# A change to a kernel

A Trainium2 kernel in Tile. Each change is traced through the code before it is run; then its result is given, and at the end why.

## The inputs

From the reference program:

~~~python
D_MODEL = 1024
BATCH = 1
SEQ = 128
DEPTH = 1
DEC_BATCH = 1
DEC_SEQ = 1024
PAST_LEN = 128
GRID_W = 64
EPS = 1e-6
D_SSD = 2 * D_MODEL
SSD_HEADDIM = 64
SSD_HEADS = D_SSD // SSD_HEADDIM
SSD_STATE = 128
SSD_GROUPS = 4
SSD_CONV = 3
SSD_CHUNK = 128
BC_W = SSD_GROUPS * SSD_STATE
CONV_CH = D_SSD + 2 * BC_W
D_SGU = D_MODEL
SGU_CHUNK = 128
SGU_GROUP_DIM = 128
SGU_GROUPS = D_SGU // SGU_GROUP_DIM
D_FF = 2816
FFN_CONV = 3
SPLIT_Z = D_SSD
SPLIT_XBC = SPLIT_Z + CONV_CH
SPLIT_DT = SPLIT_XBC + 2 * SSD_HEADS
SPLIT_U = SPLIT_DT + D_SGU
SPLIT_V = SPLIT_U + D_SGU
SPLIT_GA = SPLIT_V + D_MODEL
IN_COLS = SPLIT_GA + D_MODEL
kernel_name = "hybrid_ssd_sgu_convffn_flow_step"
_first_inputs = setup_inputs
_narrow_inputs = setup_inputs
~~~

The reference program's inputs, by name, type and shape:

~~~text
x_prompt: float32 [1, 128, 1024]
x_sample: float32 [1, 1024, 1024]
state_ssd_fwd: float32 [1, 1, 32, 64, 128]
state_ssd_bwd: float32 [1, 1, 32, 64, 128]
c: float32 [1, 1024]
c_ctx: float32 [1024]
w_mod: float32 [1, 1024, 6144]
b_mod: float32 [1, 6144]
norm_mix_pre: float32 [1, 1024]
norm_mix_post: float32 [1, 1024]
norm_ffn_pre: float32 [1, 1024]
norm_ffn_post: float32 [1, 1024]
w_in: float32 [1, 1024, 9280]
ssd_conv_w: float32 [1, 3, 3072]
ssd_conv_b: float32 [1, 3072]
ssd_a_log: float32 [1, 2, 32]
ssd_dt_bias: float32 [1, 2, 32]
ssd_d: float32 [1, 32]
ssd_norm: float32 [1, 2048]
sgu_norm_w: float32 [1, 1024]
sgu_norm_b: float32 [1, 1024]
sgu_w: float32 [1, 8, 128, 128]
sgu_b: float32 [1, 8, 128]
w_branch_ssd: float32 [1, 2048, 1024]
w_branch_sgu: float32 [1, 1024, 1024]
w_out: float32 [1, 1024, 1024]
ffn_w_up: float32 [1, 1024, 5632]
ffn_conv_w: float32 [1, 3, 3, 5632]
ffn_conv_b: float32 [1, 5632]
ffn_w_down: float32 [1, 2816, 1024]
~~~

## The kernel

This version passes the check below. Parts that the changes do not touch are left out, as marked.

~~~python
import concourse.bass as bass
import concourse.tile as tile
from concourse import mybir
F32 = mybir.dt.float32
F32R = mybir.dt.float32r
AF = mybir.ActivationFunctionType
ALU = mybir.AluOpType
AX = mybir.AxisListType
PSUM = bass.MemoryType.PSUM
DRAM = bass.MemoryType.DRAM
EPS = 1e-6
T = 1152
NL = 1024
NC = 9
NTB = 3
TB = 384
GW = T + 1
NFF = 22
P_G1, P_G2, P_BM, P_C = 0, 8, 16, 64
P_CW, P_CB, P_D, P_SN = 80, 152, 176, 192
P_DT, P_AL, P_LW, P_LB = 208, 209, 210, 218
P_PM, P_PF = 226, 234
NPAR = 242
P_FW, P_FB = 0, 396
MT_DT, MT_U, MT_B, MT_C, MT_X, MT_Z, MT_GA, MT_GB = 0, 1, 9, 13, 17, 33, 49, 57
NGATE = [1, 1, 1, 0, 1, 1, 1, 0, 1, 1, 1, 0, 1, 1, 1, 0, 0]
NACT = 4
NXM, NWM, GBUF = 4, 10, 7
LAG0 = 12
LASTK = 4
P_SCAN, P_HT, P_MOD, P_DECAY = 50, 100, 200, 200
def gcol(t):
    return t if t < NL else t + 1
def segs(t0, t1):
    out = []
    if t0 < NL:
        out.append((t0, min(t1, NL), 0))
    if t1 > NL:
        out.append((max(t0, NL), t1, 1))
    return out
class Weights:
    def __init__(self, nc, pool, plan, ahead_load=3):
        self.nc, self.pool, self.plan = nc, pool, plan
        self.raw, self.parts, self.room = {}, {}, {}
        self.nl = self.ns = self.nu = 0
        self.al = ahead_load
    def _load(self):
        src = self.plan[self.nl]
        w = self.pool.tile([128, 512], F32, tag="wr", name=f"wr{self.nl}", bufs=3)
        self.nc.sync.dma_start(w if len(src.shape) == 2 else w.rearrange("p (k m) -> p k m", m=src.shape[2]), src)
        self.raw[self.nl] = w
        self.nl += 1
    def _split(self):
        i = self.ns
        w = self.raw.pop(i)
        if i in self.room:
            hi, lo = self.room[i]()
        else:
            hi = self.pool.tile([128, 512], F32R, tag="wh", name=f"wh{i}", bufs=4)
            lo = self.pool.tile([128, 512], F32R, tag="wl", name=f"wl{i}", bufs=4)
        self.nc.scalar.copy(hi, w)
        self.nc.vector.tensor_tensor(lo, w, hi.bitcast(F32), op=ALU.subtract)
        self.parts[i] = (hi, lo)
        self.ns += 1
    def advance(self, n):
        for _ in range(n):
            if self.ns < len(self.plan):
                while self.nl <= self.ns:
                    self._load()
                self._split()
            while self.nl < min(self.ns + self.al, len(self.plan)):
                self._load()
    def take(self, n):
        out = []
        for _ in range(n):
            while self.ns <= self.nu:
                self.advance(1)
            out.append(self.parts.pop(self.nu))
            self.nu += 1
        return out
def body(tc, A, O):
    nc = tc.nc
    V, S, PE, SP, GP = nc.vector, nc.scalar, nc.tensor, nc.sync, nc.gpsimd
    RT = "right"
    def pool(name, bufs=1, **kw):
        if kw.get("space") != DRAM:
            kw["reuse_waits"] = "tile"
        cm = tc.tile_pool(name=name, bufs=bufs, **kw)
        return cm, cm.__enter__()
    def close(*cms):
        for cm in cms:
            cm.__exit__(None, None, None)
    dr_cm, dr = pool("dram", space=DRAM)
    c_cm, cp = pool("const")
    h_cm, hp = pool("hT")
    w_cm, wp = pool("w")
    acs_scr = dr.tile([16, 2, 2, NC, 128], F32, name="acs_scr")
    ysgu_scr = dr.tile([8, 128, T], F32, name="ysgu_scr")
    yssd_scr = dr.tile([16, 128, GW], F32, name="yssd_scr")
    ga_scr = dr.tile([8, 128, T], F32, name="ga_scr")
    gb_scr = dr.tile([8, 128, T], F32, name="gb_scr")
    x1_scr = dr.tile([NC, 128, 1024], F32, name="x1_scr")
    g_scr = dr.tile([NFF, 128, T], F32, name="g_scr")
    gate_scr = dr.tile([4, 1024], F32, name="gate_scr")
    par = cp.tile([128, NPAR], F32, name="par")
    SP.dma_start(par, A["par"])
    cst = cp.tile([128, 4, 128], F32, name="cst")
    SP.dma_start(cst, A["cst"])
    ident, Lo, Up, ones = (cst[:, i, :] for i in range(4))
    mhalf = cp.tile([128, 1], F32, name="mhalf")
    GP.memset(mhalf, -0.5)
    epst = cp.tile([128, 1], F32, name="epst")
    GP.memset(epst, EPS)
    ssq = cp.tile([128, T], F32, name="ssq")
    modc = cp.tile([128, 48, 2], F32, name="modc")
    gate_mts = [MT_GA + i for i in range(8)] + [MT_GB + i for i in range(8)]
    seq0 = [MT_DT, MT_B, MT_C, MT_X]
    rounds = []
    for q in range(17):
        r = []
        if q + 1 < 16:
            r.append(MT_X + q + 1)
# ... lines 123 to 131 left out
    def both(mts):
        return [A["w_in"][mt, :, 4 * i:4 * i + 4] for mt in mts for i in range(2)]
# ... lines 134 to 162 left out
    W = Weights(nc, wp, plan)
    def mod_load(tile_, b, chs=(0, 1)):
        hs = {}
        for ch in chs:
            for r in range(2):
                hs[ch, r] = tile_(f"wmod{b}{ch}{r}").rearrange("p (k m) -> p k m", k=4)
                SP.dma_start(hs[ch, r], A["w_mod"][b, ch, r])
        return hs
    class cond:
        pass
    def cond_cols(pool_):
        cond.cs = pool_.tile([128, 8, 32], F32, name="cs")
        V.memset(cond.cs, 0.0)
        S.activation(cond.cs[:, :, 0:2], par[:, P_C:P_C + 16].rearrange("p (k s) -> p k s", s=2), AF.Silu)
    def mod_block(tile_, ps, b, hs):
        chs = sorted({ch for ch, _ in hs})
        for i, ch in enumerate(chs):
            for r in range(2):
                for j in range(4):
                    PE.matmul(ps[32 * j:32 * j + 32, 256 * i:256 * i + 256], lhsT=cond.cs[:, 4 * r + j, :], rhs=hs[ch, r][:, j, :],
                              start=r == 0, stop=r == 1, tile_position=(0, 32 * j))
        n = 256 * len(chs)
        row = tile_(f"modrow{b}{chs[0]}")[:, :n]
        S.copy(row, ps[:, :n])
        return row, 4 * b + 2 * chs[0], n // 128
    def mod_cols(tile_, ps, pt, b, hs, goff=None):
        row, c0, n = mod_block(tile_, ps, b, hs)
        for i in range(n):
            PE.transpose(pt[:, 128 * i:128 * i + 128], row[:, 128 * i:128 * i + 128], ident)
        m = modc[:, c0:c0 + n, :]
        V.tensor_reduce(m, pt[:, :128 * n].rearrange("p (i j s) -> p i s j", i=n, j=4)[:, :, 0:2, :], axis=AX.X, op=ALU.add)
        V.tensor_tensor(m, m, par[:, P_BM + c0:P_BM + c0 + n].unsqueeze(2).to_broadcast([128, n, 2]), op=ALU.add)
        if goff is not None:
            o = goff + c0 % 8
            V.scalar_tensor_tensor(m, m, 1.0, par[:, o:o + n].unsqueeze(2).to_broadcast([128, n, 2]), op0=ALU.add, op1=ALU.mult)
    def mod_dot(wt, junk, cc, m):
        for s in range(2):
            V.scalar_tensor_tensor(junk if s == 0 else wt, wt, 1.0, cc[:, s, :], op0=ALU.mult, op1=ALU.mult,
                                   accum_out=modc[:, m, s:s + 1])
    def mod_finish(c0, w=None, one=0.0):
        m = modc[:, c0:c0 + 8, :]
        V.tensor_tensor(m, m, par[:, P_BM + c0:P_BM + c0 + 8].unsqueeze(2).to_broadcast([128, 8, 2]), op=ALU.add)
        if w is not None:
            V.scalar_tensor_tensor(m, m, one, par[:, w:w + 8].unsqueeze(2).to_broadcast([128, 8, 2]), op0=ALU.add, op1=ALU.mult)
    def mod_rows(ps, room, gi, c0):
        PE.transpose(ps[:16, :128], modc[:, c0:c0 + 8, :].rearrange("p k s -> p (k s)"), ident)
        row = room[:16, :128]
        S.copy(row, ps[:16, :128])
        for s in range(2):
            SP.dma_start(gate_scr[2 * gi + s:2 * gi + s + 1, :].rearrange("o (k m) -> (o k) m", m=128), row[s:16:2, :])
    hh = hp.tile([128, 8, T], F32R, tag="hh", name="hh")
    hl = hp.tile([128, 8, T], F32R, tag="hl", name="hl")
    def rstd(x, n):
        V.tensor_scalar(x, x, 1.0 / n, EPS, op0=ALU.mult, op1=ALU.add)
        GP.tensor_tensor(x, x, mhalf.to_broadcast([128, x.shape[1]]), op=ALU.pow)
    def queue_behind(later, earlier):
        tc.add_manual_dep(later.ins, earlier.ins.name,
                          mybir.DependencyInfo(mybir.DependencyClass.NoSync, mybir.DependencyReason.DATA), reason="order")
    def build_hT(f, ps, hh, hl, t0, xs, ks, seg_shift, seg_scale):
# ... lines 222 to 224 left out
        for j, k in enumerate(ks):
            for i, x in enumerate(xs):
                PE.transpose(pv[:, j, 128 * i:128 * i + 128], x[:, 128 * k:128 * k + 128], ident)
        for j, k in enumerate(ks):
            for a, b, s in segs(t0, t0 + n):
                S.activation(fv[:, j, a - t0:b - t0], pv[:, j, a - t0:b - t0], AF.Identity,
                             scale=modc[:, 8 * seg_scale + k, s:s + 1], bias=modc[:, 8 * seg_shift + k, s:s + 1])
        hi, lo = (h[:, ks[0]:ks[0] + nk, t0:t0 + n] for h in (hh, hl))
        V.tensor_copy(hi, fv)
        V.tensor_tensor(lo, fv, hi.bitcast(F32), op=ALU.subtract)
    def gemm_cm(ps, parts, kh, kl, cols, first=True, last=True):
        n = len(parts) * 4
        for k in range(n):
            wh, wl = (p.rearrange("p (k m) -> p k m", m=128)[:, k % 4, :] for p in parts[k // 4])
            xh, xl = kh[:, k, cols], kl[:, k, cols]
            PE.matmul(ps, lhsT=wh, rhs=xh, start=first and k == 0, stop=False)
            PE.matmul(ps, lhsT=wh, rhs=xl, start=False, stop=False)
            PE.matmul(ps, lhsT=wl, rhs=xh, start=False, stop=last and k == n - 1)
# ... lines 243 to 247 left out
    def tbank(name):
        return pt_.tile([128, 512], F32, tag="t", name=name)
    def gbank(name):
        return pg.tile([128, 512], F32, tag="g", name=name)
    sr_cm, spr = pool("ssdR", side=RT)
    pad = spr.tile([128, T + 3], F32, name="pad")
    V.memset(pad, 0.0)
    V.memset(ssq, 0.0)
    TD = 640
    xd = spr.tile([128, T], F32, tag="z", name="xd")[:, :TD]
# ... lines 258 to 260 left out
    rs = ap.tile([128, NC], F32, name="rs0")
    xt = [ap.tile([128, 1024], F32, tag="x", name=f"x{c}", bufs=9) for c in range(NC)]
    def mtile(name):
        if name.startswith("wmod"):
            return ap.tile([128, 1024], F32, tag="wmod", name=name, bufs=NWM)
        return ap.tile([128, 1024], F32, tag="modrow", name=name, bufs=1)
    def x_load(tb):
        for c in range(3 * tb, 3 * tb + 3):
            SP.dma_start(xt[c], A["x"][128 * c:128 * c + 128, :])
    def x_norm(tb):
        r = slice(3 * tb, 3 * tb + 3)
        for c in range(3 * tb, 3 * tb + 3):
            jk = ap.tile([128, 1024], F32, tag="xj", name=f"xj{c}", bufs=2)
            S.activation(jk, xt[c], AF.Square, accum_out=rs[:, c:c + 1])
        rstd(rs[:, r], 1024)
        for c in range(3 * tb, 3 * tb + 3):
            V.tensor_scalar(xt[c], xt[c], rs[:, c:c + 1], None, op0=ALU.mult)
    def hT0(tb, ks):
        for k in ks:
            f = ap.tile([128, TB], F32, tag="hf", name=f"hf{tb}{k}", bufs=2)
            build_hT(f, tbank(f"pht{tb}{k}"), hh, hl, TB * tb, xt[3 * tb:3 * tb + 3], [k], 0, 1)
    def pad_in(tb, ps):
        for t0, t1, s in segs(TB * tb, TB * tb + TB):
            S.copy(pad[:, gcol(t0) + 1:gcol(t0) + 1 + t1 - t0], ps[:, t0 - TB * tb:t1 - TB * tb])
    def quarter(tb, ps, part, kq):
        for k in (2 * kq, 2 * kq + 1):
            wh, wl = (p.rearrange("p (k m) -> p k m", m=128)[:, k % 4, :] for p in part)
            xh, xl = hh[:, k, TB * tb:TB * tb + TB], hl[:, k, TB * tb:TB * tb + TB]
            PE.matmul(ps, lhsT=wh, rhs=xh, start=k == 0, stop=False)
            PE.matmul(ps, lhsT=wh, rhs=xl, start=False, stop=False)
            PE.matmul(ps, lhsT=wl, rhs=xh, start=False, stop=k == 7)
    def mod_load0(kq):
        return {b: mod_load(mtile, b, (kq % 2,)) for b in (kq // 2, 2 + kq // 2)}
    def mod_cols0(kq, hs):
        for b in (kq // 2, 2 + kq // 2):
            bank = tbank(f"pm{b}{kq}")
            with tc.high_priority(offset=P_MOD):
                mod_cols(mtile, bank[:, :256], bank[:, 256:], b, hs[b], P_G1 if b >= 2 else None)
    mw = [None] * 4
    x_load(0)
    mw[0] = mod_load0(0)
    W.advance(2)
    x_load(1)
    mw[1] = mod_load0(1)
    x_load(2)
    mw[2] = mod_load0(2)
    mw[3] = mod_load0(3)
    pu = [[gbank(f"pu0{tb}")[:, :TB] for tb in range(NTB)],
          [p.tile([128, 512], F32, tag=t, name=f"pu1{t}")[:, :TB] for p, t in ((pyo, "yo"), (pyd, "yd"), (pst, "st"))]]
    parts = {}
    def start(kq, tbs):
        for tb in tbs:
            if kq == 0:
                x_norm(tb)
            with tc.high_priority(offset=P_HT):
                hT0(tb, (2 * kq, 2 * kq + 1))
            for i in range(2):
                quarter(tb, pu[i][tb], parts[kq // 2][i], kq)
            if kq == 3:
                for j in range(2):
                    lo, hi = max(TB * tb, TD * j), min(TB * tb + TB, (TD, T)[j])
                    if lo < hi:
                        r = slice(64 * j, 64 * j + 64)
                        S.activation(xd[r, lo - TD * j:hi - TD * j], pu[0][tb][r, lo - TB * tb:hi - TB * tb],
                                     AF.Identity, bias=par[r, P_DT:P_DT + 1])
                pad_in(tb, pu[1][tb])
    mod_cols0(0, mw[0])
    parts[0] = W.take(2)
    start(0, (0, 1))
    mod_cols0(1, mw[1])
    start(1, (0, 1))
    start(0, (2,))
    start(1, (2,))
    W.advance(2)
    parts[1] = W.take(2)
    mod_cols0(2, mw[2])
    mod_cols0(3, mw[3])
    start(2, range(3))
    W.advance(2)
    start(3, range(3))
    close(a_cm)
    def inproj(sink):
        parts = W.take(2)
        for tb in range(NTB):
            ps = gbank("gps")[:, :TB]
            gemm_cm(ps, parts, hh, hl, slice(TB * tb, TB * tb + TB))
            W.advance(1 if tb else 0)
            sink(tb, ps)
            yield
    pending = []
    def run_unit(u, step=None):
        gen, tails = u
        for _ in gen:
            if pending:
                pending.pop(0)()
            if step:
                step()
        while pending:
            pending.pop(0)()
        pending.extend(tails)
    k_cm, kp = pool("tok")
    nb = kp.tile([128, NC, 64], F32, name="nb")
    wst = kp.tile([128, NC, 64], F32, name="wst")
    cdk = kp.tile([128, 8, 2, 32], F32, name="cdk")
    sb_cm, spb = pool("ssdB")
    u_cm, up = pool("dt")
    lndt = up.tile([128, NC, 64], F32, name="lndt")
    def softplus():
        e = up.tile([128, TD], F32, tag="dte", name="dte")
        s2 = up.tile([128, TD], F32, name="dts2")
        pl = up.tile([128, TD], F32, name="dtp")
        S.activation(e, xd, AF.Abs)
        S.activation(e, e, AF.Exp, scale=-1.0)
        V.tensor_scalar(pl, e, 2.0, None, op0=ALU.add)
        V.reciprocal(pl, pl)
        V.tensor_tensor(e, e, pl, op=ALU.mult)
        S.activation(s2, e, AF.Square)
        V.tensor_scalar(pl, s2, 1.0 / 17, None, op0=ALU.mult)
        for n in range(7, 0, -1):
            V.scalar_tensor_tensor(pl, pl, 1.0 / (2 * n + 1), s2, op0=ALU.add, op1=ALU.mult)
        V.scalar_tensor_tensor(pl, pl, 1.0, e, op0=ALU.add, op1=ALU.mult)
        V.tensor_scalar(xd, xd, 0.0, None, op0=ALU.max)
        V.scalar_tensor_tensor(xd, pl, 2.0, xd, op0=ALU.mult, op1=ALU.add)
        acol = up.tile([128, 1], F32, name="acol")
        S.activation(acol, par[:, P_AL:P_AL + 1], AF.Exp)
        V.tensor_scalar(acol, acol, -1.0, None, op0=ALU.mult)
        V.tensor_scalar(xa, xd, acol, None, op0=ALU.mult)
    xa = up.tile([128, TD], F32, name="xa")
    dtt = up.tile([128, NC, 64], F32, name="dtt")
    adt = up.tile([128, NC, 64], F32, name="adt")
    acst = up.tile([128, NC, 64], F32, name="acst")
    tot = up.tile([128, NC, 64], F32, name="tot")
    def decays():
        for src, dst in ((xd, dtt), (xa, adt)):
            ps = tbank("pdt")
            for i in range(4):
                PE.transpose(ps[:, 128 * i:128 * i + 128], src[:, 128 * i:128 * i + 128], ident)
            pv = ps.rearrange("p (c m) -> p c m", m=128)
            S.copy(dst[:, 0:4, :], pv[:, :, 0:64])
            V.tensor_copy(dst[:, 5:9, :], pv[:, :, 64:128])
        ps = tbank("pdt4")
        for j, src in enumerate((xd, xa)):
            PE.transpose(ps[:, 128 * j:128 * j + 128], src[:, 512:640], ident)
        for j, dst in enumerate((dtt, adt)):
            V.tensor_copy(dst[:, 4, :], ps[:, 128 * j:128 * j + 64])
        for d in range(2):
            a_d = adt[:, :, 32 * d:32 * d + 32]
            for lhs, dst in (((Lo, Up)[d], acst), (ones, tot)):
                pv = tbank(f"pacs{d}")[:, :288].rearrange("p (c h) -> p c h", h=32)
                PE.matmul(pv, lhsT=lhs, rhs=a_d, start=True, stop=True)
                V.tensor_copy(dst[:, :, 32 * d:32 * d + 32], pv)
        rows = up.tile([64, NC, 128], F32, name="rows")
        for b in range(3):
            ps = tbank(f"prow{b}")
            for i in range(3):
                PE.transpose(ps[:64, 128 * i:128 * i + 128], acst[:, 3 * b + i, :], ident)
            V.tensor_copy(rows[:, 3 * b:3 * b + 3, :], ps[:64, :384].rearrange("p (c m) -> p c m", m=128))
        for d in range(2):
            for h in range(2):
                SP.dma_start(acs_scr[:, d, h], rows[32 * d + h:32 * d + 32:2, :, :])
        V.tensor_scalar(lndt, dtt, 1e-18, None, op0=ALU.max)
        S.activation(lndt, lndt, AF.Ln)
        V.tensor_tensor(nb, lndt, acst, op=ALU.subtract)
        V.tensor_tensor(wst, tot, acst, op=ALU.subtract)
        S.activation(wst, wst, AF.Exp)
        V.tensor_tensor(wst, wst, dtt, op=ALU.mult)
        S.activation(cdk[:, :, 0, :], tot[:, 0:8, 0:32], AF.Exp)
        for k in range(8):
            S.activation(cdk[:, k, 1, :], tot[:, 7 - k, 32:64], AF.Exp)
    groups, xq = {}, {}
    def silu(x, room=None):
        t = pad[:, 1:1 + x.shape[1]] if room is None else room
        S.activation(t, x, AF.Tanh)
        V.scalar_tensor_tensor(x, t, 1.0, x, op0=ALU.add, op1=ALU.mult)
        if room is None:
            GP.memset(pad[:, NL + 1:NL + 2], 0.0)
    V.tensor_scalar(par[:, P_CW:P_CB + 24], par[:, P_CW:P_CB + 24], 0.5, None, op0=ALU.mult)
    def conv_gen(dst, cch, inp=True):
        if inp:
            yield from inproj(pad_in)
        w = [par[:, P_CW + 24 * i + cch:P_CW + 24 * i + cch + 1] for i in range(3)]
        S.activation(dst, pad[:, 1:1 + GW], AF.Identity, scale=w[1], bias=par[:, P_CB + cch:P_CB + cch + 1])
        V.scalar_tensor_tensor(dst, pad[:, 0:GW], w[0], dst, op0=ALU.mult, op1=ALU.add)
        V.scalar_tensor_tensor(dst, pad[:, 2:2 + GW], w[2], dst, op0=ALU.mult, op1=ALU.add)
        silu(dst, None if inp else up.tile([128, GW], F32, name="tanh0"))
    def to_tok(src, dst, nm, b):
        ps = tbank(f"pt{nm}{b}")
        for i in range(3):
            o = gcol(384 * b + 128 * i)
            PE.transpose(ps[:, 128 * i:128 * i + 128], src[:, o:o + 128], ident)
        S.copy(dst[:, 3 * b:3 * b + 3, :], ps[:, :384].rearrange("p (c m) -> p c m", m=128))
    class spa:
        pass
    def b_unit(g, inp=True):
        BT = spb.tile([128, GW], F32, tag="BT", name=f"BT{g}")
        Bt = spb.tile([128, NC, 128], F32, tag="Btok", name=f"Btok{g}")
        groups[g] = [BT, Bt]
        return conv_gen(BT, 16 + g, inp), [lambda b=b: to_tok(BT, Bt, f"B{g}", b) for b in range(3)]
    def c_unit(g):
        CT = spb.tile([128, GW], F32, tag="CT", name=f"CT{g}", bufs=2)
        def cb(b):
            if b == 0:
                groups[g] += [CT, spa.p.tile([128, 2, NC, 128], F32, tag="CB", name=f"CB{g}")]
            BT, _, _, CB = groups[g]
            pv = tbank(f"pcb{g}{b}")[:, :384].rearrange("p (c i) -> p c i", i=128)
            for i in range(3):
                o = gcol(384 * b + 128 * i)
                PE.matmul(pv[:, i, :], lhsT=BT[:, o:o + 128], rhs=CT[:, o:o + 128], start=True, stop=True)
            for d in range(2):
                V.tensor_tensor(CB[:, d, 3 * b:3 * b + 3, :], pv, (Lo, Up)[d].unsqueeze(1).to_broadcast([128, 3, 128]), op=ALU.mult)
        return conv_gen(CT, 20 + g), [lambda b=b: cb(b) for b in range(3)]
    def x_unit(q):
        X = spb.tile([128, GW], F32, tag="X", name=f"X{q}", bufs=3)
        def tok(b):
            if b == 0:
                xq[q] = (X, spa.p.tile([128, NC, 128], F32, tag="Xtok", name=f"Xtok{q}", bufs=2))
            to_tok(X, xq[q][1], f"X{q}", b)
        return conv_gen(X, q), [lambda b=b: tok(b) for b in range(3)]
    def z_unit(q):
        X = xq[q][0]
        def gen():
            zt = spr.tile([128, T], F32, tag="z", name=f"z{q}")
            def sink(tb, ps):
                S.activation(zt[:, TB * tb:TB * tb + TB], ps, AF.Copy, scale=0.5)
            yield from inproj(sink)
            silu(zt)
            for t0, t1, s in segs(0, T):
                xs = X[:, gcol(t0):gcol(t0) + t1 - t0]
                V.tensor_tensor(xs, xs, zt[:, t0:t1], op=ALU.mult)
                S.activation(zt[:, t0:t1], xs, AF.Square)
            V.tensor_tensor(ssq, ssq, zt, op=ALU.add)
            S.activation(X, X, AF.Copy, scale=par[:, P_SN + q:P_SN + q + 1])
            SP.dma_start(yssd_scr[q], X)
        return gen(), []
    class gtp:
        pass
    def gate_unit(dst):
        def sink(tb, ps):
            o = gtp.p.tile([128, TB], F32, tag="gt", name="gt", bufs=gtp.bufs)
            S.copy(o, ps)
            SP.dma_start(dst[:, TB * tb:TB * tb + TB], o)
        return inproj(sink), []
    def unit_of(mt):
        if mt >= MT_GB:
            return gate_unit(gb_scr[mt - MT_GB])
        if mt >= MT_GA:
            return gate_unit(ga_scr[mt - MT_GA])
        if mt >= MT_Z:
            return z_unit(mt - MT_Z)
        if mt >= MT_X:
            return x_unit(mt - MT_X)
        if mt >= MT_C:
            return c_unit(mt - MT_C)
        return b_unit(mt - MT_B)
    def cc_of(s):
        return [2 * s, 2 * s + 1] if s < 4 else [8]
    Rt, EPt, Ht = {}, {}, {}
    def ssd_loads(q, s):
        cc = cc_of(s)
        n = len(cc)
        R = spa.p.tile([128, 2, 2, 2, 128], F32, tag="R", name=f"R{q}{s}", bufs=3)
        if n == 2:
            SP.dma_start(R.rearrange("p d h c i -> p (d h) (c i)"),
                         acs_scr[q, :, :, cc[0]:cc[0] + 2].rearrange("d h c i -> (d h) (c i)").unsqueeze(0).to_broadcast([128, 4, 256]))
        else:
            SP.dma_start(R[:, :, :, 0, :].rearrange("p d h i -> p (d h) i"),
                         acs_scr[q, :, :, cc[0]].rearrange("d h i -> (d h) i").unsqueeze(0).to_broadcast([128, 4, 128]))
        Rt[q, s] = R
        if s < 4:
            E = spa.p.tile([128, 2, 2, 128], F32, tag="EP", name=f"EP{q}{s}", bufs=2)
            for h in range(2):
                SP.dma_start(E[64 * h:64 * h + 64].rearrange("p d c i -> p d (c i)"),
                             acs_scr[q, :, h, cc[0]:cc[0] + 2].rearrange("d c i -> d (c i)").unsqueeze(0).to_broadcast([64, 2, 256]))
            EPt[q, s] = E
        if s == 4:
            H = spa.p.tile([128, 8, 2, 128], F32, tag="H", name=f"H{q}", bufs=2)
            SP.dma_start(H[:, 0], A["h0"][q])
            Ht[q] = H
    def ssd(q):
        g = q // 4
        _, Bt, CT, CB = groups[g]
        X, Xt = xq[q]
        Dc = par[:, P_D + q:P_D + q + 1]
        def mstage(s):
            cc = cc_of(s)
            n = len(cc)
            R = Rt[q, s]
            for d in range(2):
                for h in range(2):
                    col = 32 * d + 2 * q + h
                    for i, c in enumerate(cc):
                        r = R[:, d, h, i, :]
                        if 4 * d + 2 * h + i < NACT:
                            S.activation(r, r, AF.Identity, bias=nb[:, c, col:col + 1])
                        else:
                            V.tensor_scalar(r, r, nb[:, c, col:col + 1], 60.0, op0=ALU.add, op1=ALU.min)
            Rv = R.rearrange("p d h c i -> p (d h) c i")[:, :, :n]
            if NACT:
                V.tensor_scalar(Rv[:, :NACT // 2], Rv[:, :NACT // 2], 60.0, None, op0=ALU.min)
            S.activation(Rv, Rv, AF.Exp)
            if s < 4:
                S.activation(EPt[q, s], EPt[q, s], AF.Exp)
            for d in range(2):
                if n == 2:
                    r = R[:, d].rearrange("p h c i -> p h (c i)")
                    cb = CB[:, d, cc[0]:cc[0] + 2, :].rearrange("p c i -> p (c i)").unsqueeze(1).to_broadcast([128, 2, 256])
                else:
                    r = R[:, d, :, 0, :]
                    cb = CB[:, d, cc[0], :].unsqueeze(1).to_broadcast([128, 2, 128])
                V.tensor_tensor(r, r, cb, op=ALU.mult)
            V.tensor_tensor(R[:, 0, :, :n], R[:, 0, :, :n], R[:, 1, :, :n], op=ALU.add)
        def xw(c0, n, d, dst):
            wv = wst[:, c0:c0 + n, 32 * d + 2 * q:32 * d + 2 * q + 2].unsqueeze(3).to_broadcast([128, n, 2, 64])
            V.tensor_tensor(dst.rearrange("p c (h e) -> p c h e", h=2), Xt[:, c0:c0 + n].rearrange("p c (h e) -> p c h e", h=2),
                            wv, op=ALU.mult)
        def chain(s):
            H = Ht[q]
            ks = [2 * s, 2 * s + 1] if s < 3 else [6]
            n = len(ks)
            x0 = spa.p.tile([128, 2, 128], F32, tag="xwf", name=f"xwf{q}{s}", bufs=2)[:, :n]
            x1 = spa.p.tile([128, 2, 128], F32, tag="xwb", name=f"xwb{q}{s}", bufs=2)[:, :n]
            xw(ks[0], n, 0, x0)
            cb0 = 7 - ks[-1]
            xw(cb0, n, 1, x1)
            ps = pst.tile([128, 2, 2, 128], F32, tag="st", name=f"pst{q}{s}")
            for i, k in enumerate(ks):
                PE.matmul(ps[:, i, 0, :], lhsT=Bt[:, k, :], rhs=x0[:, i, :], start=True, stop=True)
                PE.matmul(ps[:, i, 1, :], lhsT=Bt[:, 7 - k, :], rhs=x1[:, 7 - k - cb0, :], start=True, stop=True)
            for i, k in enumerate(ks):
                cd = cdk[:, k, :, 2 * q:2 * q + 2].unsqueeze(3).to_broadcast([128, 2, 2, 64])
                V.tensor_tensor(H[:, k + 1].rearrange("p d (h e) -> p d h e", h=2), H[:, k].rearrange("p d (h e) -> p d h e", h=2),
                                cd, op=ALU.mult)
                V.tensor_tensor(H[:, k + 1], H[:, k + 1], ps[:, i], op=ALU.add)
        def ctx_state():
            x0 = spa.p.tile([128, 2, 128], F32, tag="xwf", name=f"xwc{q}", bufs=2)
            for d in range(2):
                xw(8, 1, d, x0[:, d:d + 1])
            ps = pst.tile([128, 2, 2, 128], F32, tag="st", name=f"pstc{q}")
            so = spa.p.tile([128, 2, 128], F32, tag="so", name=f"so{q}")
            for d in range(2):
                PE.matmul(ps[:, 0, d, :], lhsT=x0[:, d, :], rhs=Bt[:, 8, :], start=True, stop=True)
            S.copy(so, ps[:, 0])
            for d in range(2):
                SP.dma_start(O[2 + d][0, 0, 2 * q:2 * q + 2].rearrange("h p n -> (h p) n"), so[:, d, :])
        def main(s):
            cc = cc_of(s)
            n = len(cc)
            R = Rt.pop((q, s))
            o = gcol(128 * cc[0])
            if s < 4:
                H = Ht[q]
                yo = pyo.tile([128, 2, 2, 128], F32, tag="yo", name=f"yo{q}{s}")
                for i, c in enumerate(cc):
                    for d in range(2):
                        k = c if d == 0 else 7 - c
                        PE.matmul(yo[:, d, i, :], lhsT=H[:, k, d, :], rhs=CT[:, 128 * c:128 * c + 128], start=True, stop=True)
            yd = pyd.tile([128, 512], F32, tag="yd", name=f"yd{q}{s}")[:, :128 * n]
            for i, c in enumerate(cc):
                for h in range(2):
                    PE.matmul(yd[64 * h:64 * h + 64, 128 * i:128 * i + 128], lhsT=Xt[:, c, 64 * h:64 * h + 64],
                              rhs=R[:, 0, h, i, :], start=True, stop=True, tile_position=(0, 64 * h))
            xv = X[:, o:o + 128 * n]
            if s < 4:
                E = EPt.pop((q, s))
                V.tensor_tensor(E, E, yo, op=ALU.mult)
                V.scalar_tensor_tensor(xv, xv, Dc, E[:, 0].rearrange("p c i -> p (c i)"), op0=ALU.mult, op1=ALU.add)
                V.tensor_tensor(xv, xv, E[:, 1].rearrange("p c i -> p (c i)"), op=ALU.add)
                V.tensor_tensor(xv, xv, yd, op=ALU.add)
            else:
                V.scalar_tensor_tensor(xv, xv, Dc, yd, op0=ALU.mult, op1=ALU.add)
        def nxt(s):
            if q + 1 < 16:
                ssd_loads(q + 1, s)
        def step(*fs):
            def run():
                for f, *a in fs:
                    f(*a)
            return run
        pro = [step((mstage, 4), (chain, 0)), step((mstage, 0), (chain, 1)), step((chain, 2)), step((chain, 3))]
        outs = [step((mstage, 1), (main, 4), (ssd_loads, q, 2)), step((mstage, 2), (main, 0), (ssd_loads, q, 3), (ctx_state,)),
                step((mstage, 3), (main, 1), (nxt, 4)), step((main, 2), (nxt, 0)), step((main, 3), (nxt, 1))]
        return pro, outs
    def merge(fills, steps):
        nf = 3 * len(fills)
        st = {"k": 0, "d": 0}
        def adv():
            with tc.high_priority(offset=P_SCAN):
                steps[st["d"]]()
            st["d"] += 1
        def step():
            st["k"] += 1
            while st["d"] < len(steps) * st["k"] // nf:
                adv()
        for f in fills:
            run_unit(unit_of(f), step)
        while st["d"] < len(steps):
            adv()
    def flush():
        while pending:
            pending.pop(0)()
    run_unit(b_unit(0, False))
    with tc.high_priority(offset=P_DECAY):
        softplus()
    def decays_first():
        with tc.high_priority(offset=P_DECAY):
            decays()
# ... lines 667 to 675 left out
    after = None
# ... lines 677 to 688 left out
                def nxt_steps(i, q=q, lazy=lazy):
                    if not lazy:
                        flush()
                        lazy.extend(ssd(q + 1))
                    return lazy[0][i]()
# ... lines 694 to 701 left out
    yu_cm, yup = pool("yu")
    u_cm, up = pool("sgu")
    vtok = up.tile([128, NC, 1024], F32, name="vtok")
    wsT = up.tile([128, 8, 128], F32, name="wsT")
    sb = up.tile([128, 8, 128], F32, name="sb")
    stat = up.tile([128, NC, 2, 6], F32, name="stat")
    def bias(hb):
        ps = tbank(f"prs{hb}")
        PE.matmul(ps, lhsT=ones, rhs=wsT[:, 4 * hb:4 * hb + 4, :], start=True, stop=True)
        for g in range(4 * hb, 4 * hb + 4):
            V.scalar_tensor_tensor(sb[:, g, :], ps[:, 128 * (g % 4):128 * (g % 4) + 128], par[:, P_LB + g:P_LB + g + 1], sb[:, g, :],
                                   op0=ALU.mult, op1=ALU.add)
    vw = [yup.tile([128, 8, TB], F32R, tag=f"yu{n}", name=f"vw{n}").rearrange("p k t -> p (k t)") for n in "hl"]
    for i in v_at:
        for k in range(6):
            W.room[i + k] = lambda r=slice(512 * k, 512 * k + 512): [t[:, r] for t in vw]
    def v_tile(h, c, parts):
        ps = gbank(f"pv{h}{c}")
        t = slice(128 * c, 128 * c + 128)
        for k in range(8):
            wh, wl = parts[k]
            PE.matmul(ps, lhsT=hh[:, k, t], rhs=wh, start=k == 0, stop=False)
            PE.matmul(ps, lhsT=hl[:, k, t], rhs=wh, start=False, stop=False)
            PE.matmul(ps, lhsT=hh[:, k, t], rhs=wl, start=False, stop=k == 7)
        v = vtok[:, c, 512 * h:512 * h + 512]
        cpy = S.copy(v, ps)
        V.bn_stats(stat[:, c, h, :], v)
        return cpy
    mv = up.tile([128, NC, 2], F32, name="mv")
    rv = up.tile([128, NC], F32, name="rv")
    def layernorm(tb):
        r = slice(3 * tb, 3 * tb + 3)
        for c in range(3 * tb, 3 * tb + 3):
            V.bn_aggr(mv[:, c, :], stat[:, c])
        V.tensor_copy(rv[:, r], mv[:, r, 1])
        rstd(rv[:, r], 1)
        for c in range(3 * tb, 3 * tb + 3):
            V.tensor_scalar(vtok[:, c], vtok[:, c], mv[:, c, 0:1], rv[:, c:c + 1], op0=ALU.subtract, op1=ALU.mult)
    def u_unit(g):
        def sink(tb, ps):
            pt = tbank(f"psg{g}{tb}")
            for i in range(3):
                PE.matmul(pt[:, 128 * i:128 * i + 128], lhsT=vtok[:, 3 * tb + i, 128 * g:128 * g + 128], rhs=wsT[:, g, :],
                          start=True, stop=True)
            o = up.tile([128, TB], F32, tag="vt", name=f"sg{g}{tb}", bufs=3)
            V.scalar_tensor_tensor(o.rearrange("p (c i) -> p c i", i=128), pt[:, :TB].rearrange("p (c i) -> p c i", i=128),
                                   par[:, P_LW + g:P_LW + g + 1], sb[:, g, :].unsqueeze(1).to_broadcast([128, 3, 128]),
                                   op0=ALU.mult, op1=ALU.add)
            V.tensor_tensor(o, o, ps, op=ALU.mult)
            if tb == 0:
                S.copy(yu[0][:, g], o)
                V.tensor_tensor(yu[1][:, g], o, yu[0][:, g].bitcast(F32), op=ALU.subtract)
            else:
                SP.dma_start(ysgu_scr[g, :, TB * tb:TB * tb + TB], o)
        return inproj(sink), []
    def xm(name):
        return rp.tile([128, 1024], F32, tag="xm", name=name, bufs=NXM)
    cc = up.tile([128, 2, 1024], F32, name="cc")
    junk = rp.tile([128, 1024], F32, tag="gate", name="mjunk")
    mods = []
    def mod_load1():
        m = len(mods)
        if m < 32:
            wt = xm(f"wmt{m}")
            SP.dma_start(wt, A["w_modt"][m])
            mods.append(wt)
    def mod_step():
        m = mod_step.n
        if m < 32:
            mod_step.n += 1
            mod_dot(mods[m], junk, cc, 16 + m)
            mod_load1()
            if m % 8 == 7:
                i = m // 8
                mod_finish(16 + m - 7, (P_PM, None, P_G2, P_PF)[i], 1.0 if i == 2 else 0.0)
                if i in (0, 3):
                    mod_rows(pst.tile([128, 512], F32, tag="st", name=f"pmr{i}"),
                             up.tile([128, 128], F32, tag="mrow", name=f"mrow{i}"), i // 3, 16 + m - 7)
    mod_step.n = 0
    def loads(c):
        if c == 0:
            SP.dma_start(cc.rearrange("p s k -> p (s k)"), A["cond"].to_broadcast([128, 2048]))
        elif c == 1:
            SP.dma_start(wsT, A["sgu_w"])
            SP.dma_start(sb, A["sgu_b"].to_broadcast([128, 1024]).rearrange("p (g i) -> p g i", g=8))
        elif c < 4:
            mod_load1()
            mod_load1()
    for h in range(2):
# ... lines 791 to 793 left out
        for c in range(NC):
# ... lines 795 to 801 left out
            if h == 0 and c in (6, 7):
                bias(c - 6)
            if h and c % 3 == 2:
                layernorm(c // 3)
        W.advance(2)
    yu = [yup.tile([128, 8, TB], F32R, tag=f"yu{n}", name=f"yu{n}_0") for n in "hl"]
# ... lines 808 to 816 left out
    for tb in range(NTB):
        r = rb[:, TB * tb:TB * tb + TB]
        ps = tbank(f"pssq{tb}")
        PE.matmul(ps[:, :TB], lhsT=ones, rhs=r, start=True, stop=True)
        S.activation(r, ps[:, :TB], AF.Sqrt, scale=1.0 / 2048, bias=epst)
        V.reciprocal(r, r)
    close(st_cm, yd_cm, yo_cm, t_cm, g_cm)
    h2h = hp.tile([128, 8, T], F32R, tag="hh", name="h2h")
    h2l = hp.tile([128, 8, T], F32R, tag="hl", name="h2l")
# ... lines 826 to 828 left out
    def gbank2(name):
        return pg.tile([128, 512], F32, tag="g", name=name)
    def gate_tile(i):
        t = rp.tile([128, 1024], F32, tag="gate", name=f"gate{i}")
        SP.dma_start(t, gate_scr[i:i + 1, :].to_broadcast([128, 1024]))
        return t
    def y_load(kind, tb, k):
        r = xm(f"yr{kind}{tb}{k}")[:, :2 * TB].rearrange("p (i t) -> p i t", i=2)
        for i in range(2):
            if kind == "u":
                SP.dma_start(r[:, i, :], ysgu_scr[k + i, :, TB * tb:TB * tb + TB])
            else:
                for a, b, s in segs(TB * tb, TB * tb + TB):
                    SP.dma_start(r[:, i, a - TB * tb:b - TB * tb], yssd_scr[k + i, :, gcol(a):gcol(a) + b - a])
        return r
    def y_split(r, dst, k):
        for i in range(2):
            S.copy(dst[0][:, k + i], r[:, i])
            V.tensor_tensor(dst[1][:, k + i], r[:, i], dst[0][:, k + i].bitcast(F32), op=ALU.subtract)
    def token_rms(c, m, src, gate, x_src, name):
        a2 = rp.tile([128, 2], F32, tag="a2", name=f"{name}a2{c}", bufs=4)
# ... lines 850 to 854 left out
        r = rp.tile([128, 1], F32, tag="a1", name=f"{name}a1{c}", bufs=4)
        V.tensor_tensor(r, a2[:, 0:1], a2[:, 1:2], op=ALU.add)
        rstd(r, 1024)
        for i in range(2):
            h = slice(512 * i, 512 * i + 512)
            V.scalar_tensor_tensor(jk[:, h], src[i], r, gate[:, h], op0=ALU.mult, op1=ALU.mult)
            V.tensor_tensor(xr[:, h], xr[:, h], jk[:, h], op=ALU.add)
        return xr, jk
    gate = gate_tile(0)
    ys = [bp.tile([128, 16, TB], F32R, tag=f"ys{n}", name=f"ys{n}_0") for n in "hl"]
    for k in range(0, 16, 2):
        y_split(y_load("s", 0, k), ys, k)
    for tb in range(NTB):
# ... lines 868 to 870 left out
        def out_k(k):
            if k == 0:
                outs.extend([po.tile([128, 512], F32, tag=f"o{c}{h}", name=f"o{tb}{c}{h}") for h in range(2)] for c in range(3))
# ... lines 874 to 886 left out
        for mt in range(8):
            gt = []
            for nm, scr in (("a", ga_scr), ("b", gb_scr)):
                t = rp.tile([128, TB], F32, tag="gt", name=f"g{nm}{tb}{mt}", bufs=3)
# ... lines 891 to 909 left out
            V.tensor_tensor(gt[1], gt[1], p1, op=ALU.mult)
            V.tensor_tensor(gt[0], gt[0], gt[1], op=ALU.add)
            if mt < 7:
                mh, ml = (bp.tile([128, TB], F32R, tag=f"m{n}", name=f"m{n}{tb}{mt}", bufs=2) for n in "hl")
            else:
                mh, ml = (rp.tile([128, TB], F32R, tag="hf", name=f"m{n}{tb}{mt}", bufs=2) for n in "hl")
            if mt >= 2:
                out_k(mt - 2)
            S.copy(mh, gt[0])
            V.tensor_tensor(ml, gt[0], mh.bitcast(F32), op=ALU.subtract)
            mg[mt] = (mh, ml)
            if mt == 0 and tb:
# ... lines 922 to 924 left out
        if tb < 2:
            ys = [bp.tile([128, 16, TB], F32R, tag=f"ys{n}", name=f"ys{n}_{tb + 1}") for n in "hl"]
            yu = [yup.tile([128, 8, TB], F32R, tag=f"yu{n}", name=f"yu{n}_{tb + 1}") for n in "hl"]
# ... lines 928 to 930 left out
        def rms(c, o, m=None):
            g = gate if c < 8 else gate_tile(1)
            x1, m = token_rms(c, m, o, g, A["x"][128 * c:128 * c + 128, :], "m")
            SP.dma_start(x1_scr[c], x1)
            a1 = rp.tile([128, 1], F32, tag="a1", name=f"n{c}", bufs=4)
            S.activation(m, x1, AF.Square, accum_out=a1)
            rstd(a1, 1024)
            V.tensor_scalar(m, x1, a1, None, op0=ALU.mult)
            return m
        def hT(c, ms, ks, tag):
            f = rp.tile([128, TB], F32, tag="hf", name=f"hf{c}{ks[0]}", bufs=2)
            ps = po.tile([128, 512], F32, tag=f"o{tag // 2}{tag % 2}", name=f"pht{c}{ks[0]}")
            build_hT(f, ps, h2h, h2l, 128 * c, ms, ks, 3, 4)
        def behind(tb=tb, outs=outs):
            ms = [rms(c, outs[c - 3 * tb]) for c in range(3 * tb, 3 * tb + 3)]
            return [lambda k=k: hT(3 * tb, ms, [k], k % 6) for k in range(8)]
    close(b_cm, yu_cm)
    f_cm, fp = pool("ffn")
    fpar = fp.tile([128, 440], F32, name="fpar")
    SP.dma_start(fpar, A["fpar"])
    U = [[fp.tile([128, 18, 66], F32, name=f"U{i}{j}") for j in range(2)] for i in range(2)]
# ... lines 952 to 956 left out
    def up_gemm(kk, half, parts, tb):
        u = U[half][kk % 2]
        ps = gbank2(f"pup{kk}{half}{tb}")[:, :TB]
        gemm_cm(ps, parts, h2h, h2l, slice(TB * tb, TB * tb + TB))
        for a, b, s in segs(TB * tb, TB * tb + TB):
            src = ps[:, a - TB * tb:b - TB * tb]
            if s == 0:
                S.copy(u[:, a // 64:b // 64, 1:65], src.rearrange("p (r c) -> p r c", c=64))
            else:
                S.copy(u[:, 16, 1:66], src[:, 0:65])
                S.copy(u[:, 17, 0:65], src[:, 63:128])
    def ffn_conv(kk, half):
        fc = kk + NFF * half
        u = U[half][kk % 2]
        acc = fp.tile([128, T], F32, tag=f"acc{half}", name=f"acc{fc}", bufs=2)
        w = [fpar[:, P_FW + 44 * i + fc:P_FW + 44 * i + fc + 1] for i in range(9)]
        av = acc.rearrange("p (r c) -> p r c", c=64)
        S.activation(av, u[:, :, 1:65], AF.Identity, scale=w[4], bias=fpar[:, P_FB + fc:P_FB + fc + 1])
        for i in range(9):
            if i == 4:
# ... lines 977 to 979 left out
            tap = V.scalar_tensor_tensor(av[:, r0:r1], u[:, r0 + dy - 1:r1 + dy - 1, dx:dx + 64], w[i], av[:, r0:r1],
                                         op0=ALU.mult, op1=ALU.add)
            if i == 0 and taps:
                queue_behind(tap, taps[-1])
            taps.append(tap)
        return acc
    def down_mm(outs, k, parts, g, c):
        mh, ml = g
        cs_ = slice(128 * c, 128 * c + 128)
        for h in range(2):
            wh, wl = parts[h]
            PE.matmul(outs[c][h], lhsT=mh[:, cs_], rhs=wh, start=k == 0, stop=False)
            PE.matmul(outs[c][h], lhsT=ml[:, cs_], rhs=wh, start=False, stop=False)
            PE.matmul(outs[c][h], lhsT=mh[:, cs_], rhs=wl, start=False, stop=k == NFF - 1)
    def split_g(src, k, nm, bufs):
        mh = fp.tile([128, TB], F32R, tag="gh", name=f"gh{nm}{k}", bufs=bufs)
        ml = fp.tile([128, TB], F32R, tag="gl", name=f"gl{nm}{k}", bufs=bufs)
        S.copy(mh, src)
        V.tensor_tensor(ml, src, mh.bitcast(F32), op=ALU.subtract)
        return mh, ml
    def pair_end(kk):
        b = ffn_conv(kk, 1) if kk == 0 else None
        a = ffn_conv(kk, 0)
        b = b or ffn_conv(kk, 1)
        S.activation(a, a, AF.Gelu_apprx_tanh)
        V.tensor_tensor(a, a, b, op=ALU.mult)
        SP.dma_start(g_scr[kk, :, TB:T], a[:, TB:T])
        gl[kk] = split_g(a[:, :TB], kk, "0_", GBUF)
    def out_banks(tb):
        return [[po.tile([128, 512], F32, tag=f"o{c}{h}", name=f"fo{tb}{c}{h}") for h in range(2)] for c in range(3)]
    for kk in range(NFF):
        if kk == 0:
            ms = [rms(c, outs[c - 6], fp.tile([128, T], F32, tag=f"acc{c % 2}", name=f"m{c}", bufs=2)[:, :1024]) for c in range(6, 9)]
            order = [(0, 0), (0, 1), (1, 0)]
            for i, (j, half) in enumerate(order):
                pp = (pp if i else []) + [W.take(2)]
                for tb in range(2):
                    up_gemm(j, half, pp[i], tb)
                    k = 2 * i + tb - 1
                    if 0 <= k < 3:
                        for h in range(3):
                            hT(6 + k, [ms[k]], list(range(3 * h, min(3 * h + 3, 8))), (3 * k + h) % 6)
                if i == 0:
                    W.advance(2)
            gates = [gate_tile(2), fp.tile([128, 1024], F32, name="gate3")]
            SP.dma_start(gates[1], gate_scr[3:4, :].to_broadcast([128, 1024]))
            for j, half in ((0, 1), (0, 0), (1, 0)):
                up_gemm(j, half, pp[1 + j] if j or half else W.take(2), 2)
# ... lines 1028 to 1046 left out
    def final(outs, tb, evac):
        srcs = []
        for c in range(3):
            src, m = outs[c], None
            if evac:
# ... lines 1052 to 1055 left out
                m = fp.tile([128, 1024], F32, tag="jk", name=f"jk{tb}{c}")
# ... lines 1057 to 1066 left out
    def g_load(tb, kk):
        r = fp.tile([128, TB], F32, tag="gr", name=f"gr{tb}{kk}", bufs=3)
        SP.dma_start(r, g_scr[kk, :, TB * tb:TB * tb + TB])
        return split_g(r, kk, f"{tb}_", GBUF)
    def room(i, j):
        t = fp.tile([128, T], F32R, tag=f"acc{j % 2}", name=f"wacc{i}", bufs=2)
        return t[:, :512], t[:, 512:1024]
# ... lines 1074 to 1100 left out
    def tiles(w, nk):
        return np.ascontiguousarray(w.reshape(nk, 128, -1, 128).transpose(2, 1, 0, 3))
    def cols(v):
        return v.reshape(-1, 128).T
# ... lines 1105 to 1140 left out
_OUTS = [(1, 128, 1024), (1, 1024, 1024), (1, 1, 32, 64, 128), (1, 1, 32, 64, 128)]
def kernel(**inputs):
# ... lines 1143 to 1148 left out
    for n, v in lay.items():
        arrays[f"in_{n}"] = v
        args[n] = nc.dram_tensor(f"in_{n}", v.shape, F32, kind="ExternalInput").ap()
    outs = [nc.dram_tensor(f"out_{i}", s, F32, kind="ExternalOutput").ap() for i, s in enumerate(_OUTS)]
# ... lines 1153 to 1157 left out
~~~

## The check

Each version is built for the chip and then run in the instruction-level simulator with its race detector on. The run must end, and the outputs must be finite and agree with the reference within bounds. A version can fail by a data race, a semaphore race, a deadlock, NaN or inf, wrong values, a read of memory that it has not written, or a refusal by the build. The simulator fills memory that was never written with NaN and refuses most reads of bytes that still belong to an earlier tile. Tile gives a tile its slot at its first write; tiles of one tag take their slots in the order in which the code first writes them, while other ready work may be reordered; a deadlock over slots is found when the kernel is built.

## Change 1, to the kernel above

~~~diff
--- before.py
+++ after.py
@@ -24,7 +24,7 @@
 P_FW, P_FB = 0, 396
 MT_DT, MT_U, MT_B, MT_C, MT_X, MT_Z, MT_GA, MT_GB = 0, 1, 9, 13, 17, 33, 49, 57
 NGATE = [1, 1, 1, 0, 1, 1, 1, 0, 1, 1, 1, 0, 1, 1, 1, 0, 0]
-NACT = 4
+BIG = 3e38
 NXM, NWM, GBUF = 4, 10, 7
 LAG0 = 12
 LASTK = 4
@@ -550,14 +550,7 @@
                     col = 32 * d + 2 * q + h
                     for i, c in enumerate(cc):
                         r = R[:, d, h, i, :]
-                        if 4 * d + 2 * h + i < NACT:
-                            S.activation(r, r, AF.Identity, bias=nb[:, c, col:col + 1])
-                        else:
-                            V.tensor_scalar(r, r, nb[:, c, col:col + 1], 60.0, op0=ALU.add, op1=ALU.min)
-            Rv = R.rearrange("p d h c i -> p (d h) c i")[:, :, :n]
-            if NACT:
-                V.tensor_scalar(Rv[:, :NACT // 2], Rv[:, :NACT // 2], 60.0, None, op0=ALU.min)
-            S.activation(Rv, Rv, AF.Exp)
+                        S.activation(r, r, AF.Exp, bias=nb[:, c, col:col + 1])
             if s < 4:
                 S.activation(EPt[q, s], EPt[q, s], AF.Exp)
             for d in range(2):
@@ -567,7 +560,7 @@
                 else:
                     r = R[:, d, :, 0, :]
                     cb = CB[:, d, cc[0], :].unsqueeze(1).to_broadcast([128, 2, 128])
-                V.tensor_tensor(r, r, cb, op=ALU.mult)
+                V.scalar_tensor_tensor(r, r, BIG, cb, op0=ALU.min, op1=ALU.mult)
             V.tensor_tensor(R[:, 0, :, :n], R[:, 0, :, :n], R[:, 1, :, :n], op=ALU.add)
         def xw(c0, n, d, dst):
             wv = wst[:, c0:c0 + n, 32 * d + 2 * q:32 * d + 2 * q + 2].unsqueeze(3).to_broadcast([128, n, 2, 64])
~~~

### Trace

1. The diff, hunk by hunk.
   - Hunk 1: the constant `NACT = 4` goes and `BIG = 3e38` comes. No buffer is touched.
   - Hunk 2, in `mstage`: the additive pass (ScalarE `Identity` for some slices, VectorE add and min 60 for the rest), the clamp over `Rv[:, :NACT // 2]` and the single `Exp` over `Rv` go. Each slice `r = R[:, d, h, i, :]`, [128,128], gets `S.activation(r, r, AF.Exp, bias=nb[:, c, col:col + 1])`. Tag "R" (bufs=3) and `nb` are touched.
   - Hunk 3: the mask multiply `V.tensor_tensor(r, r, cb, op=ALU.mult)` becomes `V.scalar_tensor_tensor(r, r, BIG, cb, op0=ALU.min, op1=ALU.mult)`, on the same `r` and `cb`.

2. Names. `NACT` was read in the branch, the `if` and the slice of `mstage`, and all three go in hunk 2. `BIG` is at module level, so `mstage` sees it. 3e38 lies below the fp32 maximum of about 3.4e38, so the immediate is finite. Closed.

3. Coverage of R: is every element read later still written and exponentiated?
   - At s=0, `cc_of(0)` = [0, 1], so n=2 and the loops give 2·2·2 = 8 activations that cover all [d,h,i]. The DMA fills `(d h) (c i)` as 4 by 256, the same extent.
   - At s=3, cc=[6, 7] and the trips are the same.
   - At s=4, cc=[8] and n=1: four activations at i=0. The DMA writes `R[:, :, :, 0, :]`; the multiply reads `R[:, d, :, 0, :]`; the add reads `:n`. The slot i=1 is neither written nor read.

   The region that the old `Rv[:, :, :n]` covered equals the union of the new slices.

4. Column of the bias. `col = 32 * d + 2 * q + h`: for q=0 the values are 0, 1, 32, 33; for q=15 they are 30, 31, 62, 63, within the 64 columns of `nb`. `nb` is written by `V.tensor_tensor(nb, lndt, acst, op=ALU.subtract)` in `decays`, before any scan step. The operand is [128,1] fp32, a per-partition bias. The Trainium skill's ScalarE page gives func(scale·in + bias), so `Exp` with this bias computes exp(acs_i + lndt_t − acs_t), the old quantity without its upper limit. Closed for unclamped elements.

5. Ordering. The removed instructions carried the VectorE-to-ScalarE waits inside the stage. The chain is now DMA into R, ScalarE in place on disjoint slices, VectorE multiply, VectorE add, TensorE read in `main`. Every link is an access to the tile R, from which Tile derives the semaphore. No two engines touch one slice without such a link, and no PSUM access is altered. `EPt` keeps its own `Exp`. Allocation order of tags "R" and "EP" is unchanged because `ssd_loads` is unchanged. No new race or slot cycle appears.

6. Legality of the new VectorE instruction. For n=2, `r` is [128,2,256] and `cb` is [128,2,256] with a zero-step middle dim; for n=1 both are [128,2,128]. All are fp32 SBUF on partitions 0 to 127, so both inputs start in the same quadrant. The scalar is an immediate. The form with a broadcast second tensor has the same operand shape class that the old multiply read. Closed.

7. Range of the exponent. How large does acs_i + nb_t become? For d=0, `acst` is a product with `Lo` of `adt`, and `adt` is dt·A with A = −exp(A_log), from `V.tensor_scalar(acol, acol, -1.0, None, op0=ALU.mult)`. The sums descend along the chunk. On kept entries (i ≥ t) acs_i − acs_t ≤ 0. On masked entries (i < t) the difference is positive: the sum of |A|·dt over up to 127 tokens. fp32 exp overflows past about 88.7. A mean |A|·dt of about 0.75 suffices across a chunk, less the |ln dt| that `lndt` may subtract. With |A|=8 and dt=0.1 the sum is about 102 and lndt is −2.3, so the exponent is near 99 and the result is inf. For d=1 the mirrored entries do the same.

8. Was the limit active in the passing code? Both branches there applied 60 before `Exp`, so the largest value written was about e^60 = 1.1e26, finite. The input routine is not printed, so the exact dt and A are unknown; 32 heads per direction and 9 chunks give many chances for one extreme sum. An overflow in R is therefore likely, though not provable from these lines.

9. Does an inf spoil the result? Masked `cb` is exactly 0, since `CB` is `pv` times `Lo` or `Up`. min(inf, 3e38) = 3e38, and 3e38·0 = 0, so inf·0 never forms. Kept entries have exponents at or below lndt up to rounding, so the min leaves them alone. The add over d and the matmul in `main` then see finite, correct numbers. Values F and NaN in the output are closed by the min.

10. Does the inf itself count? Between the activation and the min, R holds inf in SBUF as the output of a ScalarE instruction. The failure list names "NaN or inf", and outcome E includes inf "on the way", not only in an output. The min comes one instruction after the value is already written. The old order, limit first and `Exp` second, never wrote such a value. Nothing in the new code limits the argument before `Exp`.

11. Weighing. Indices, coverage, ordering, shapes and final arithmetic hold. The one remaining exposure is the unlimited `Exp` on masked entries, which writes inf into R when a chunk's decay sum exceeds about 88. If the intermediate is tolerated, the version passes through the min; if finiteness is enforced at each instruction, it stops at the first overflowing slice in `mstage`. The forecast is an inf on the way, with real uncertainty about both the data range and the strictness of that check.

Verdict before the run: it produces NaN or inf (chance of passing: 42 in 100).

### Result

The version produced NaN or inf.

~~~text
NonfiniteError: dt.float32@R04_1075_set:[[1024, 128], [1, 128]]_acted has 141 nonfinite elements, 0.860595703125%
~~~

## Trying a fix

Steps 7 and 10 found this fault. `R04` is R for q=0, s=4; 141 of the 128·128 elements of one slice, stride 1024, are nonfinite. The repair must limit the argument before `Exp`, keeping the fused bias, so R is capped at 60 − `nb`.

~~~diff
--- before.py
+++ after.py
@@ -546,4 +546,10 @@
             n = len(cc)
             R = Rt[q, s]
+            th = spa.p.tile([128, 2, 2, 2], F32, tag="th", name=f"th{q}{s}", bufs=2)
+            V.tensor_scalar(th[:, :n], nb[:, cc[0]:cc[0] + n].rearrange("p c (d m) -> p c d m", d=2)[:, :, :, 2 * q:2 * q + 2],
+                            -1.0, 60.0, op0=ALU.mult, op1=ALU.add)
+            for d in range(2):
+                V.tensor_tensor(R[:, d, :, :n], R[:, d, :, :n],
+                                th[:, :n, d, :].rearrange("p c h -> p h c").unsqueeze(3).to_broadcast([128, 2, n, 128]), op=ALU.min)
             for d in range(2):
                 for h in range(2):
~~~

min(acs, 60 − nb) + nb stays at about 60 or below, so `Exp` stays near 1.1e26 at most. Kept entries have arguments no larger than ln dt and should pass unchanged. The later min with `BIG` becomes harmless. New risks are a small tile with two slots in a pool whose free space is not printed, and the permuted broadcast operand. Both slots are released within `mstage`, so a slot cycle is unlikely. Chance of passing: 86 in 100.

The patched version passed the check.

The run confirms that the cap before `Exp` stops the refusal and that the small tile fits; it was not run on a chip, and neither half of the patch was tested alone. The patch cures the fault and keeps the fused bias. It gives up the stage without VectorE work before `Exp`: VectorE work precedes it again, now as three instructions, and the later `min` with `BIG` is left redundant. The thresholds could instead be computed once in `decays`.

## Why change 1 failed

The check refuses a nonfinite value in the result of an activation, whether or not a later instruction would remove it; the message, which names the output of an activation, and the check's list bear that out here. Before the change, `min` with 60 ran ahead of `Exp` on every slice, so no masked entry could overflow.

On a chip (not run) likely only the checker objects: by the code, inf limited to 3e38 and multiplied by the mask's 0 gives 0.

The trace in hindsight. The forecast was right. Steps 7 and 10 decided it. A detail of step 10 is false: "The min comes one instruction after the value is already written". At s=4 four activations precede the first multiply, and at s<4 eight and the `EPt` one, so the distance varies. In step 8, "Both branches there applied 60 before `Exp`" is false as worded: the ScalarE branch only added the bias, and the separate clamp over `Rv[:, :NACT // 2]` applied the 60; its conclusion holds. The numbers of step 7 recount correctly (12.7·8 = 101.6, less 2.3, is 99.3). Step 8 left open whether the unprinted inputs overflow; the result settles that they do, and settles the doubt in step 11: an intermediate inf is refused. The patched version passed, so no second fault that the check can see was hidden behind this one.

To carry over. When a limit is moved from before an `Exp` to after it, work out the largest argument over masked entries too, because the check refuses an inf as soon as an activation writes it, even if a later `min` and a zero mask would remove it.
